# A change to a kernel

A Trainium2 kernel in Tile. Each change is traced through the code before it is run; then its result is given, and at the end why.

## The reference

~~~python
import math
import jax
import jax.numpy as jnp
from jax import lax
import numpy as np
D_MODEL = 1024
BATCH = 1
SEQ = 4096
DEPTH = 1
DEC_BATCH = 8
DEC_SEQ = 8
PAST_LEN = 4096
PAGE_SIZE = 128
HEAD_DIM = 64
ATTN_HEADS = D_MODEL // 128
KV_HEADS = max(1, ATTN_HEADS // 4)
Q_PER_KV = ATTN_HEADS // KV_HEADS
ATTN_DIM = ATTN_HEADS * HEAD_DIM
KV_DIM = KV_HEADS * HEAD_DIM
WINDOW = 128
ATTN_BLOCK = WINDOW
MEM_HEADS = 4
MEM_DIM = MEM_HEADS * HEAD_DIM
N_MEM = 256
CONV_DIM = D_MODEL - ATTN_DIM - MEM_DIM
CONV_W = 3
CONV_BUF = CONV_W - 1
MIX_DIM = CONV_DIM + ATTN_DIM + MEM_DIM
IN_DIM = 4 * CONV_DIM + 2 * ATTN_DIM + 2 * KV_DIM + 2 * MEM_DIM
RMS_EPS = 1e-6
kernel_name = "hymba_conv_swa_sink_memxattn_step"
def _rmsnorm(x, g):
    xf = x.astype(jnp.float32)
    r = lax.rsqrt(jnp.mean(xf * xf, axis=-1, keepdims=True) + RMS_EPS)
    return (xf * r).astype(x.dtype) * g
def _split_cols(z):
    sizes = (CONV_DIM, CONV_DIM, CONV_DIM, CONV_DIM,
             ATTN_DIM, KV_DIM, KV_DIM, ATTN_DIM, MEM_DIM, MEM_DIM)
    idx, acc = [], 0
    for s in sizes[:-1]:
        acc += s
        idx.append(acc)
    return jnp.split(z, idx, axis=-1)
def _sink_attend(q, k, v, sink, mask):
    s = jnp.einsum('...qkgd,...skd->...kgqs', q, k).astype(jnp.float32) * (HEAD_DIM ** -0.5)
    s = jnp.where(mask, s, -jnp.inf)
    sk = sink.astype(jnp.float32)[:, :, None]
    m = jnp.maximum(jnp.max(s, axis=-1), sk)
    p = jnp.exp(s - m[..., None])
    p = p / (jnp.sum(p, axis=-1) + jnp.exp(sk - m))[..., None]
    return jnp.einsum('...kgqs,...skd->...qkgd', p.astype(v.dtype), v)
def _window_prompt(q, k, v, sink):
    b, s = q.shape[0], q.shape[1]
    nb = s // ATTN_BLOCK
    qb = q.reshape(b, nb, ATTN_BLOCK, KV_HEADS, Q_PER_KV, HEAD_DIM)
    kb = k.reshape(b, nb, ATTN_BLOCK, KV_HEADS, HEAD_DIM)
    vb = v.reshape(b, nb, ATTN_BLOCK, KV_HEADS, HEAD_DIM)
    kk = jnp.concatenate([jnp.concatenate([jnp.zeros_like(kb[:, :1]), kb[:, :-1]], axis=1), kb], axis=2)
    vv = jnp.concatenate([jnp.concatenate([jnp.zeros_like(vb[:, :1]), vb[:, :-1]], axis=1), vb], axis=2)
    a = jnp.arange(ATTN_BLOCK)[:, None]
    j = jnp.arange(2 * ATTN_BLOCK)[None, :]
    diff = a + ATTN_BLOCK - j
    blk = jnp.arange(nb)[:, None, None]
    valid_key = (blk * ATTN_BLOCK + j[None] - ATTN_BLOCK) >= 0
    mask = (diff >= 0)[None] & (diff < WINDOW)[None] & valid_key
    o = _sink_attend(qb, kk, vv, sink, mask[None, :, None, None])
    return o.reshape(b, s, ATTN_DIM)
def _window_sample(q, k, v, buf_k, buf_v, sink):
    n, t = q.shape[0], q.shape[1]
    kk = jnp.concatenate([buf_k, k], axis=1)
    vv = jnp.concatenate([buf_v, v], axis=1)
    i = jnp.arange(t)[:, None]
    j = jnp.arange(WINDOW + t)[None, :]
    diff = i + WINDOW - j
    mask = (diff >= 0) & (diff < WINDOW)
    o = _sink_attend(q, kk, vv, sink, mask)
    return o.reshape(n, t, ATTN_DIM), kk[:, -WINDOW:], vv[:, -WINDOW:]
def _mem_attend(q, mk, mv):
    s = jnp.einsum('nthd,nmhd->nhtm', q, mk).astype(jnp.float32) * (HEAD_DIM ** -0.5)
    p = jax.nn.softmax(s, axis=-1)
    o = jnp.einsum('nhtm,nmhd->nthd', p.astype(mv.dtype), mv)
    return o.reshape(q.shape[0], q.shape[1], MEM_DIM)
def _layer(x, conv_buf, buf_k, buf_v, mem_k, mem_v, g_pre, g_post, w_in, conv_w, sink, w_out, prompt):
    n, t = x.shape[0], x.shape[1]
    h = _rmsnorm(x, g_pre)
    z = h @ w_in
    cb, cc, ch, cg, q, k, v, ag, mq, mg = _split_cols(z)
    u = cc * ch
    up = jnp.concatenate([conv_buf, u], axis=1)
    conv = conv_w[0] * up[:, 0:t] + conv_w[1] * up[:, 1:t + 1] + conv_w[2] * up[:, 2:t + 2]
    out_a = jax.nn.silu(cg) * cb * conv
    new_conv = up[:, -CONV_BUF:]
    q = q.reshape(n, t, KV_HEADS, Q_PER_KV, HEAD_DIM)
    k = k.reshape(n, t, KV_HEADS, HEAD_DIM)
    v = v.reshape(n, t, KV_HEADS, HEAD_DIM)
    sink_g = sink.reshape(KV_HEADS, Q_PER_KV)
    if prompt:
        o_b = _window_prompt(q, k, v, sink_g)
        new_k, new_v = k[:, -WINDOW:], v[:, -WINDOW:]
    else:
        o_b, new_k, new_v = _window_sample(q, k, v, buf_k, buf_v, sink_g)
    out_b = jax.nn.silu(ag) * o_b
    o_c = _mem_attend(mq.reshape(n, t, MEM_HEADS, HEAD_DIM), mem_k, mem_v)
    out_c = jax.nn.silu(mg) * o_c
    y = jnp.concatenate([out_a, out_b, out_c], axis=-1) @ w_out
    return x + _rmsnorm(y, g_post), new_conv, new_k, new_v
def setup_inputs(seed: int = 0) -> dict:
    key = jax.random.key(seed)
    ks = jax.random.split(key, 20)
    f32 = jnp.float32
    nrm = lambda k, shp, sc: jax.random.normal(k, shp, f32) * sc
    return {
        "x_prompt": nrm(ks[0], (BATCH, SEQ, D_MODEL), 1.0),
        "x_sample": nrm(ks[1], (DEC_BATCH, DEC_SEQ, D_MODEL), 1.0),
        "mem_prompt": nrm(ks[2], (BATCH, N_MEM, D_MODEL), 1.0),
        "cache_win_k": nrm(ks[3], (DEPTH, DEC_BATCH, WINDOW, KV_HEADS, HEAD_DIM), 1.0),
        "cache_win_v": nrm(ks[4], (DEPTH, DEC_BATCH, WINDOW, KV_HEADS, HEAD_DIM), 1.0),
        "state_conv": nrm(ks[5], (DEPTH, DEC_BATCH, CONV_BUF, CONV_DIM), 1.0),
        "cache_mem_k": nrm(ks[6], (DEPTH, DEC_BATCH, N_MEM, MEM_HEADS, HEAD_DIM), 1.0),
        "cache_mem_v": nrm(ks[7], (DEPTH, DEC_BATCH, N_MEM, MEM_HEADS, HEAD_DIM), 1.0),
        "norm_pre": 1.0 + nrm(ks[8], (DEPTH, D_MODEL), 0.05),
        "norm_post": 1.0 + nrm(ks[9], (DEPTH, D_MODEL), 0.05),
        "norm_mem": 1.0 + nrm(ks[10], (DEPTH, D_MODEL), 0.05),
        "w_in": nrm(ks[11], (DEPTH, D_MODEL, IN_DIM), D_MODEL ** -0.5),
        "conv_w": nrm(ks[12], (DEPTH, CONV_W, CONV_DIM), CONV_W ** -0.5),
        "attn_sinks": nrm(ks[13], (DEPTH, ATTN_HEADS), 0.5),
        "w_mem_kv": nrm(ks[14], (DEPTH, D_MODEL, 2 * MEM_DIM), D_MODEL ** -0.5),
        "w_out": nrm(ks[15], (DEPTH, MIX_DIM, D_MODEL), MIX_DIM ** -0.5),
    }
def reference(x_prompt, x_sample, mem_prompt, cache_win_k, cache_win_v, state_conv,
              cache_mem_k, cache_mem_v, norm_pre, norm_post, norm_mem, w_in, conv_w,
              attn_sinks, w_mem_kv, w_out):
    xp, xs = x_prompt, x_sample
    bp, m = mem_prompt.shape[0], mem_prompt.shape[1]
    wkp, wvp, cvp, mkp, mvp, wks, wvs, cvs = [], [], [], [], [], [], [], []
    for l in range(DEPTH):
        mkv = _rmsnorm(mem_prompt, norm_mem[l]) @ w_mem_kv[l]
        mk = mkv[..., :MEM_DIM].reshape(bp, m, MEM_HEADS, HEAD_DIM)
        mv = mkv[..., MEM_DIM:].reshape(bp, m, MEM_HEADS, HEAD_DIM)
        zero_buf = jnp.zeros((xp.shape[0], CONV_BUF, CONV_DIM), xp.dtype)
        xp, cb_p, k_p, v_p = _layer(xp, zero_buf, None, None, mk, mv, norm_pre[l], norm_post[l],
                                    w_in[l], conv_w[l], attn_sinks[l], w_out[l], True)
        xs, cb_s, k_s, v_s = _layer(xs, state_conv[l], cache_win_k[l], cache_win_v[l],
                                    cache_mem_k[l], cache_mem_v[l], norm_pre[l], norm_post[l],
                                    w_in[l], conv_w[l], attn_sinks[l], w_out[l], False)
        wkp.append(k_p); wvp.append(v_p); cvp.append(cb_p); mkp.append(mk); mvp.append(mv)
        wks.append(k_s); wvs.append(v_s); cvs.append(cb_s)
    return (xp, xs, jnp.stack(wkp), jnp.stack(wvp), jnp.stack(cvp), jnp.stack(mkp), jnp.stack(mvp),
            jnp.stack(wks), jnp.stack(wvs), jnp.stack(cvs))
_drawn_inputs = setup_inputs
def setup_inputs(seed=0):
    import zlib
    import numpy as np
    out = dict(_drawn_inputs(seed))
    spreads = {}
    factors = {'attn_sinks': 8.0}
    for name, (base, spread) in spreads.items():
        noise = np.random.default_rng([zlib.crc32(name.encode()), seed]).standard_normal(out[name].shape)
        drawn = base * np.exp(spread * noise) if base else spread * noise
        out[name] = jnp.asarray(drawn.astype(out[name].dtype))
    for name, factor in factors.items():
        out[name] = (out[name] * factor).astype(out[name].dtype)
    return out
~~~

## The kernel

This version passes the check below. Parts that the changes do not touch are left out, as marked.

~~~python
from contextlib import ExitStack
import concourse.bass as bass
import concourse.tile as tile
from concourse import mybir
from concourse.masks import make_identity
from concourse._compat import with_exitstack
F32 = mybir.dt.float32
F32R = mybir.dt.float32r
U8 = mybir.dt.uint8
AF = mybir.ActivationFunctionType
ALU = mybir.AluOpType
AX = mybir.AxisListType
P = 128
D = 1024
KT = D // P
KH = KT // 2
HD = 64
NS = 64
NB = 8
NT = 4096 + NS
HW = 260
NBLK = NT // (2 * HW)
CT = 256
NCH = 4096 // CT
EPS = 1e-6
SCALE = 0.125
NEG = -3.0e38
PRODUCTS = (("A11", "B11"), ("A12", "B21"), ("S2", "T2"), ("S3", "T3"), ("S1", "T1"), ("S4", "B22"), ("A22", "T4"))
NP_ = len(PRODUCTS)
PHASES = (((8, 9), (14, 15), (16, 17), (12, 13)), ((0, 1), (2, 3), (4, 5), (6, 7)), ((10, 11), (18, 19), (20, 21)))
PLAIN_BLOCKS = 2
def f(ap):
    return ap.bitcast(F32)
@with_exitstack
def hybrid_layer(ctx: ExitStack, tc: tile.TileContext, a: dict):
    nc = tc.nc
    TE, V, S, G, DMA = nc.tensor, nc.vector, nc.scalar, nc.gpsimd, nc.sync
    const = ctx.enter_context(tc.tile_pool(name="const", bufs=1))
    tiny = ctx.enter_context(tc.tile_pool(name="tiny", bufs=3))
    gpre = const.tile([P, KT], F32, name="gpre")
    S.dma_start(gpre, a["gpre"])
    ident = const.tile([P, P], F32, name="ident")
    make_identity(nc, ident)
    ones = const.tile([P, P], F32, name="ones")
    G.memset(ones, 1.0)
    mhalf = const.tile([P, 8], F32, name="mhalf")
    G.memset(mhalf, -0.5)
    gmem = const.tile([P, KT], F32, name="gmem")
    convw = const.tile([P, 2, 3], F32, name="convw")
    zs = const.tile([P, 14, NS], F32, name="zs")
    mix_s = const.tile([P, 8, NS], F32, name="mix_s")
    rowd = [tc.dram_tile([2 * HW], F32, name=f"rowd{b}") for b in range(NBLK)]
    hd = [{o: tc.dram_tile([P, KH, HW], F32, name=f"hd{b}_{o}") for o in ("B12", *(o for _, o in PRODUCTS))}
          for b in range(NBLK)]
    sd = {}
# ... lines 56 to 58 left out
    wa = ctx.enter_context(tc.tile_pool(name="wa", bufs=3 * NP_))
    pa = ExitStack()
    wb_stack = ExitStack()
    wb = wb_stack.enter_context(tc.tile_pool(name="wb", bufs=NP_, side="right"))
    psa = ExitStack()
    hxp = pa.enter_context(tc.tile_pool(name="hx", bufs=6))
    hp = pa.enter_context(tc.tile_pool(name="hp", bufs=2))
# ... lines 66 to 68 left out
    def z_pool(where, name, w=2):
        return where.enter_context(tc.tile_pool(name=name, bufs=1))
    def open_phase(ph):
        nonlocal tp, natp, pa2, pa1
        if ph == 0:
            z = [z_pool(kept_z, f"z{n}") for n in range(4)]
            natp = own.enter_context(tc.tile_pool(name="nat", bufs=2))
# ... lines 76 to 80 left out
        else:
            tp = own.enter_context(tc.tile_pool(name="t2", bufs=6))
            z = [z_pool(own, n) for n in ("z8", "z9", "y0", "y1", "z10", "y2")]
            zp[2], zp[1] = [z[0], z[1], z[4]], [z[2], z[3], z[5]]
        if ph < 2:
            tp = own.enter_context(tc.tile_pool(name=f"t{ph}", bufs=(7, 9)[ph]))
        if ph != 1:
            psa.close()
            pa2 = psa.enter_context(tc.tile_pool(name=f"pa{ph}", bufs=2, space=bass.MemoryType.PSUM))
            if ph == 2:
                pa1 = psa.enter_context(tc.tile_pool(name="pa1", bufs=1, space=bass.MemoryType.PSUM))
    tp = natp = pa2 = pa1 = None
    def accumulator(i, w, name):
        if w == 2:
            return pa2.tile([P, 2, 512], F32, tag="xy"[i % 2], name=name, bufs=2 if pa1 is None else 1)
        return pa1.tile([P, 1, 512], F32, tag="xy"[i % 2], name=name)
    def z_tile(w, name):
        pool = zp[w].pop(0)
        used[w].append(pool)
        return pool.tile([P, w, 2, HW], F32, tag="z", name=name)
    def z_done(order):
        for w in zp:
            zp[w] += [used[w][i] for i in order if i < len(used[w])]
            used[w] = []
    late = []
    def flush():
        for fn in late:
            fn()
        late.clear()
    store_queue = [G]
    def store(dst, src):
        if store_queue[0] is G:
            G.dma_start(dst, src)
        else:
            late.append(lambda: DMA.dma_start(dst, src))
    def temp(name):
        return tp.tile([P, 2 * HW if 1 in zp else 2 + 2 * HW], F32, tag="t", name=name)
    def w_slot(qi, name):
        return (wa if qi < 3 else wb).tile([P, 2, 512], F32R, tag="w", name=name)
    def w_raw(pair, o):
        return a["w_in"][pair[int(o[1]) - 1]][:, 512 * (int(o[2]) - 1) : 512 * int(o[2])]
    def w_split(w, raw):
        copy = S.copy(w[:, 0], raw)
        if store_queue[0] is DMA:
            tc.keep_in_program_order(copy)
        V.tensor_tensor(w[:, 1], raw, f(w[:, 0]), op=ALU.subtract)
    def w_load(ph, qi, o, queue=DMA):
        pair = PHASES[ph][qi]
        raw = temp(f"wr{ph}_{qi}{o}")[:, :512]
        queue.dma_start(raw, w_raw(pair, o) if o[0] == "A" else sd[pair][o])
        return raw
# ... lines 132 to 140 left out
            V.tensor_tensor(t["A22"], s1, t["A11"], op=ALU.subtract)
# ... lines 142 to 146 left out
            V.tensor_tensor(t["A12"], t["A12"], t["A22"], op=ALU.subtract)
            keep("S4", t["A12"])
    sums_of = {}
    def to_dram(pair):
        sd[pair] = {}
        def keep(o, t):
            sd[pair][o] = tc.dram_tile([P, 512], F32, name=f"sd{pair[0]}{o}")
            store(sd[pair][o], t)
        return keep
    def x_load(b, o, parts=KH):
        kh, g0 = int(o[1]) - 1, (2 * b + int(o[2]) - 1) * HW
        t = hxp.tile([P, KH, HW], F32, tag="hx", name=f"xl{b}{o}")
        g = g0
        while g < g0 + HW:
            src, off, n = (a["xt0"], g, 320) if g < 320 else (a["xt"][(g - 320) // 384], (g - 320) % 384, 384)
            w = min(n - off, g0 + HW - g)
            for k in range(0, KH, parts):
                DMA.dma_start(t[:, k : k + parts, g - g0 : g - g0 + w], src[:, KH * kh + k : KH * kh + k + parts, off : off + w])
            g += w
        return t
    RG = 104
    rows = {}
    nat, sq, after_nat = {}, [0], [14]
    row_loads, row_spreads = [], {}
    def rows_load(b, again=False):
        rows[b] = (temp(f"rb{b}")[:, : 2 * HW] if again else natp.tile([P, 2 * HW], F32, tag="rb", name=f"rb{b}"))
        DMA.dma_start(rows[b], rowd[b].partition_broadcast(P))
    def row_load(j):
        if j < 5 * NBLK:
            g = RG * j - NS
            if 2 <= j < 10 or 12 <= j < 14:
                t = (wa if j < 7 or j == 12 else wb).tile([P, 2, 512], F32, tag="w", name=f"nat{j}")
                t = nat[j] = t.rearrange("p a n -> p (a n)")
            else:
                t = nat[j] = natp.tile([P, D], F32, tag="nat", name=f"nat{j}")
            if g < 0:
                DMA.dma_start(t[:NS], a["x_s"])
                DMA.dma_start(t[NS:RG], a["x_p"][: RG - NS, :])
            else:
                DMA.dma_start(t[:RG], a["x_p"][g : g + RG, :])
    def row_step():
        j = sq[0]
# ... lines 189 to 191 left out
        if i == 0:
            nat["r"] = tiny.tile([P, 8], F32, tag="r", name=f"r{b}", bufs=2)
        r, t = nat["r"], nat.pop(j)
        S.activation(t[:RG], t[:RG], AF.Square, accum_out=r[:RG, i : i + 1])
        if j in (10, 11) or j >= 14:
            row_loads.append(after_nat[0])
            after_nat[0] += 1
        sq[0] += 1
        if i == 4:
            G.tensor_scalar(r[:RG, 0:5], r[:RG, 0:5], 1.0 / D, EPS, op0=ALU.mult, op1=ALU.add)
            G.tensor_tensor(r[:RG, 0:5], r[:RG, 0:5], mhalf[:RG, 0:5], op=ALU.pow)
            if b == PLAIN_BLOCKS:
                nat["first"] = r
                return
            G.dma_start(rowd[b].rearrange("(i p) -> p i", p=RG), r[:RG, 0:5])
            row_spreads[b] = 2 if b < PLAIN_BLOCKS else 4
    def rows_diag():
        t = nat["diag"]
        for i in range(5):
            V.tensor_scalar(t[:, RG * i : RG * (i + 1)], ident[:RG, :RG], nat["first"][:RG, i : i + 1], None, op0=ALU.mult)
    def rows_place():
        nat["diag"] = natp.tile([P, D], F32, tag="nat", name="diag")[:RG, : 2 * HW]
    def rows_product():
        acc = pa2.tile([P, 2, 512], F32, tag="y", name="rows_y", bufs=2)[:, :, :HW]
        for half in range(2):
            TE.matmul(acc[:, half], ones[:RG], nat["diag"][:, HW * half : HW * half + HW], start=True, stop=True)
        rows[PLAIN_BLOCKS] = natp.tile([P, 2 * HW], F32, tag="rb", name="rb_first")
        S.copy(rows[PLAIN_BLOCKS].rearrange("p (a n) -> p a n", a=2), acc)
    def row_queue():
        for j in row_loads:
            row_load(j)
        row_loads.clear()
        for b in [b for b, n in row_spreads.items() if n == 1]:
            rows_load(b)
        for b in list(row_spreads):
            row_spreads[b] -= 1
            if row_spreads[b] == 0:
                del row_spreads[b]
    def gain_of(o, k):
        kk = KH * (int(o[1]) - 1) + k
        return gpre[:, kk : kk + 1]
    def gain(x, o):
        for k in range(KH):
            S.mul(x[:, k], x[:, k], gain_of(o, k))
    def scale(x, b, o):
        rb = rows[b][:, HW * (int(o[2]) - 1) : HW * int(o[2])]
        V.tensor_tensor(x, x, rb.unsqueeze(1).to_broadcast([P, KH, HW]), op=ALU.mult)
        if b >= PLAIN_BLOCKS or o != "B12":
            store(hd[b][o], x)
    def t_sum(ph, b, o):
        ops = xs[ph, b]
        if o in ("T1", "T2"):
            ops[o] = hxp.tile([P, KH, HW], F32, tag="hx", name=f"x{ph}_{b}{o}")
            x, y = ("B12", "B11") if o == "T1" else ("B22", "T1")
        else:
            x, y = ("B22", "B12") if o == "T3" else ("B21", "T2")
            ops[o] = ops["B12"] if o == "T3" else ops["B21"]
        ins = V.tensor_tensor(ops[o], ops[x], ops[y], op=ALU.subtract)
        if ph == 1:
            if store_queue[0] is DMA:
                tc.keep_in_program_order(ins)
            store(hd[b][o], ops[o])
    def split(src, name):
        hi = hp.tile([P, KH, HW], F32R, tag="hi", name=f"hi{name}")
        lo = hp.tile([P, KH, HW], F32R, tag="lo", name=f"lo{name}")
        S.copy(hi, src)
        V.tensor_tensor(lo, src, f(hi), op=ALU.subtract)
        return hi, lo
    def product(w, h, bank, first=True, last=True):
        i = 0
        for k in range(KH):
            ks = slice(k * P, (k + 1) * P)
            for l, r in ((w[:, 0, ks], h[0][:, k]), (w[:, 0, ks], h[1][:, k]), (w[:, 1, ks], h[0][:, k])):
                TE.matmul(bank[:, :HW], l, r, start=first and i == 0, stop=last and i == 3 * KH - 1)
                i += 1
# ... lines 267 to 285 left out
    def flat(z):
        return z.rearrange("p a n -> p (a n)")
    def tokens(b):
        return slice(2 * HW * b, 2 * HW * (b + 1))
# ... lines 290 to 300 left out
        V.tensor_tensor(lo, z, f(hi), op=ALU.subtract)
        store(f(qd[0, idx, :, tokens(b)]), f(hi))
        store(f(qd[1, idx, :, tokens(b)]), f(lo))
    def finish_v(b, z):
        t = temp(f"v{b}")[:, : 2 * HW]
        S.copy(t, flat(z))
        if b == 0:
            S.copy(zs[:, 5, :], t[:, :NS])
        if b == NBLK - 1:
            store(a["o_vp"], t[:, 2 * HW - P :])
        store(vd[:, tokens(b)], t)
    def finish_gate(b, z, idx, zsi):
        z = flat(z)
        th = temp(f"th{b}_{idx}")[:, : 2 * HW]
        S.activation(th, z, AF.Tanh, scale=0.5)
        V.scalar_tensor_tensor(th, th, 1.0, z, op0=ALU.add, op1=ALU.mult)
        if b == 0:
            V.tensor_copy(zs[:, zsi, :], th[:, :NS])
        store(md[idx, :, tokens(b)], th)
    ub_prev, us_of = [None, None], []
    def us_load():
        for ct in range(2):
            us_of.append(tiny.tile([P, NB, 10], F32, tag="us", name=f"us{ct}", bufs=2))
            DMA.dma_start(us_of[ct][:, :, 0:2], a["convst"][ct])
    def finish_conv_gate(b, ct, zg):
        zg = flat(zg)
        th = temp(f"cth{b}_{ct}")[:, : 2 * HW]
        S.activation(th, zg, AF.Tanh, scale=0.5)
        V.scalar_tensor_tensor(zg, th, 1.0, zg, op0=ALU.add, op1=ALU.mult)
    def finish_conv(b, ct, zc, zh, zg, zb):
# ... lines 331 to 334 left out
        V.scalar_tensor_tensor(zg, zb, 0.5, zg, op0=ALU.mult, op1=ALU.mult)
# ... lines 336 to 345 left out
        ub_prev[ct] = tiny.tile([P, 2], F32, tag=f"tail{ct}", name=f"tail{b}_{ct}", bufs=2)
# ... lines 347 to 349 left out
        acc = temp(f"cacc{b}_{ct}")[:, :n]
        parts = [(ub, acc[:, ns:n], m, None)]
# ... lines 352 to 360 left out
        V.tensor_tensor(acc, acc, zg, op=ALU.mult)
# ... lines 362 to 365 left out
        jobs = []
# ... lines 367 to 389 left out
    def h_load(i):
        if i < len(steps) and steps[i][0] == 2:
            ph, b, p = steps[i]
            o = PRODUCTS[p][1]
            t = hxp.tile([P, KH, HW], F32, tag="hx", name=f"x{ph}_{b}{o}")
            DMA.dma_start(t, hd[b][o])
            xs.setdefault((ph, b), {})[o] = t
    def h_split(i):
        if i < len(steps):
            ph, b, p = steps[i]
            o = PRODUCTS[p][1]
            hs[i] = split(xs[ph, b][o], f"{ph}_{b}{o}")
    def x_of(ph, b, o, parts=KH):
        if ph == 0 or b < PLAIN_BLOCKS:
            t = x_load(b, o, parts)
        else:
            t = hxp.tile([P, KH, HW], F32, tag="hx", name=f"x{ph}_{b}{o}")
            DMA.dma_start(t, hd[b][o])
        xs.setdefault((ph, b), {})[o] = t
    def x_gain(ph, b, o):
        if ph == 0 or b < PLAIN_BLOCKS:
            gain(xs[ph, b][o], o)
    def x_scale(ph, b, o):
        if ph == 0 or b < PLAIN_BLOCKS:
            scale(xs[ph, b][o], b, o)
    def x_ready(ph, b, o):
        x_gain(ph, b, o)
        x_scale(ph, b, o)
    def next_block(ph, b, p):
# ... lines 419 to 421 left out
        jobs = []
        if nph < 2:
            jobs += {0: "B11", 3: "B21 B12", 4: "B22"} .get(p, "").split() if ph == 0 else \
                    {0: "B11", 3: "B21", 4: "B12", 5: "B22"}.get(p, "").split()
            jobs = [load(o) for o in jobs]
        if p < 3 and ph == 0:
            jobs.append(lambda: t_sum(ph, b, f"T{p + 2}"))
        if ph == 0:
            jobs.append(row_queue)
            if 1 <= p < 6:
                jobs.append(row_step)
        if p == 1 and nph == 1 and nb < PLAIN_BLOCKS:
            jobs.append(lambda: rows_load(nb, nb > 0))
        if nph < 2:
            jobs += [ready(o) for o in {4: "B11", 5: "B21 B12", 6: "B22"}.get(p, "").split()]
            if p == 6:
                jobs.append(lambda: t_sum(nph, nb, "T1"))
        return jobs
    PLAIN = (("A21", "B11", "x"), ("A11", "B11", "y"), ("A22", "B21", "x"), ("A12", "B21", "y"),
             ("A21", "B12", "x"), ("A11", "B12", "y"), ("A22", "B22", "x"), ("A12", "B22", "y"))
    raw0, zz, pending, h0, kept = {}, {}, {}, {}, {}
    def x_split(b, o, meanwhile=lambda: None):
        x = xs[0, b][o]
        h0[b, o] = hi, lo = [hp.tile([P, KH, HW], F32R, tag=n, name=f"{n}0_{b}{o}") for n in ("hi", "lo")]
        for k in range(KH):
            if k == 1:
                meanwhile()
            g = gain_of(o, k)
            S.mul(hi[:, k], x[:, k], g)
            V.scalar_tensor_tensor(lo[:, k], x[:, k], g, f(hi[:, k]), op0=ALU.mult, op1=ALU.subtract)
    def first_w(o, *qs):
        for q in qs or range(4):
            raw0[q, o] = w_load(0, q, o, S if o == "A21" else DMA)
    def first_fill(o, q, raw=None):
        ws[0, q, o] = w_slot(q, f"w0_{q}{o}")
        w_split(ws[0, q, o], raw0.pop((q, o)) if raw is None else raw)
    def first_sums(q, k):
        def again(o):
            t, w = temp(f"wa{q}{o}")[:, :512], ws[0, q, o]
            V.tensor_tensor(t, f(w[:, 0]), f(w[:, 1]), op=ALU.add)
            return t
# ... lines 463 to 472 left out
            V.tensor_tensor(t12, t12, again("S2") if q == 3 else kept[q, "S2"], op=ALU.subtract)
    def first_fills(q, *os):
        for o in os:
            first_fill(o, q, kept[q, o])
    def z_rows(b, row):
        def one(z):
            z = z.rearrange("p a b n -> p a (b n)")
            V.tensor_tensor(z, z, rows[b].unsqueeze(1).to_broadcast([P, 2, 2 * HW]), op=ALU.mult)
        return [lambda z=zz[b][q][row]: one(z) for q in range(2)]
    def plain_jobs(b, s):
        gains = lambda b, *os: [lambda o=o: x_gain(0, b, o) for o in os]
        scales = lambda b, *os: [lambda o=o: x_scale(0, b, o) for o in os]
        parts = lambda b, o: [lambda: x_split(b, o)]
        fill = lambda o: [lambda q=q: first_fill(o, q) for q in range(4)]
        sums = lambda q, k: [lambda: first_sums(q, k)]
        fills = lambda q, *os: [lambda o=o: first_fills(q, o) for o in os]
        done = lambda b, row: finish(0, b, zz[b], row)
        row = [row_step]
        return {
            (0, 0): lambda: [*fill("A11"), *parts(0, "B21")],
            (0, 1): lambda: fill("A22"),
            (0, 2): lambda: [*fill("A12"), *parts(0, "B12"), *row],
            (0, 3): lambda: [*sums(0, 0), *row, *sums(0, 1), *fills(0, "S2"), *row],
            (0, 4): lambda: [*parts(0, "B22"), *fills(0, "S3", "S1"), *row, *fills(0, "S4"), *row],
            (0, 5): lambda: [*sums(1, 0), *row, *sums(1, 1), *fills(1, "S2", "S3"), *row],
            (0, 6): lambda: [*parts(1, "B11"), *row, *fills(1, "S1", "S4"), *sums(3, 0), *row],
            (0, 7): lambda: [*row, *fills(3, "S2", "S3")],
            (1, 0): lambda: [*parts(1, "B21"), *z_rows(0, 1), *row, *row],
            (1, 1): lambda: [*z_rows(0, 0), *done(0, 1), *row, *row],
            (1, 2): lambda: [*parts(1, "B12"), *row, rows_place, *done(0, 0), *fills(3, "S1")],
            (1, 3): lambda: [lambda: rows_diag(), *sums(2, 0), *row],
            (1, 4): lambda: [lambda: rows_product(), *parts(1, "B22"), *sums(2, 1), *fills(2, "S2"),
                             *gains(2, "B11", "B21"), *row],
            (1, 5): lambda: [*fills(2, "S3", "S1", "S4"), *scales(2, "B11"), *row],
            (1, 6): lambda: [*gains(2, "B12"), *scales(2, "B21", "B12"), *row],
            (1, 7): lambda: [lambda: h_split(0), *gains(2, "B22"), *scales(2, "B22"), lambda: t_sum(0, 2, "T1"), *row,
                             *z_rows(1, 1)],
        }[b, s]()
    def plain_loads(b, s):
        if s + b == 0:
            first_w("A22")
        for j in {(0, 0): (0,), (0, 1): (1,), (0, 2): (2, 3, 4), (0, 3): (5, 6, 7), (0, 4): (8, 9, 10), (0, 5): (11,),
                  (0, 7): (12, 13)}.get((b, s), ()):
            row_load(j)
        if (b, s) == (0, 1):
            first_w("A12")
        for nb, o in {(0, 1): [(0, "B12")], (0, 2): [(0, "B22")], (0, 3): [(1, "B11")], (0, 4): [(1, "B21")],
                      (0, 6): [(1, "B12")], (0, 7): [(1, "B22")], (1, 1): [(2, "B11")], (1, 2): [(2, "B21")],
                      (1, 4): [(2, "B12")], (1, 5): [(2, "B22")]}.get((b, s), ()):
            x_of(0, nb, o)
        row_queue()
    def plain_block(b):
        banks, zz[b] = {}, [[None, None], [None, None]]
# ... lines 526 to 548 left out
    S.mul(tiny.tile([P, 8], F32, tag="mx", name="table"), mhalf, 1.0)
# ... lines 550 to 552 left out
    for _ in range(9):
# ... lines 554 to 569 left out
    mss = const.tile([P, 4], F32, name="mss")
    third = {}
    def third_start():
        keep = right.enter_context(tc.tile_pool(name="memkv", bufs=1, side="right"))
        third["mk"] = keep.tile([P, 2, 4, 256], F32R, name="mk")
        third["mkv"] = keep.tile([P, 2, 512], F32, name="mkv")
        sink, nsink = (keep.tile([P, 8], F32, name=n) for n in ("sink", "nsink"))
        third["sink"], third["nsink"] = sink, nsink
        wmask = third["wmask"] = keep.tile([P, 2, P], U8, name="wmask")
        negs = third["negs"] = keep.tile([P, 2, P], F32, name="negs")
# ... lines 580 to 584 left out
        third["pre"] = pre_stack.enter_context(tc.tile_pool(name="pre", bufs=1, side="right"))
        third["mem"] = mem_stack.enter_context(tc.tile_pool(name="mem", bufs=3, side="right"))
        third["ps"] = psa.enter_context(tc.tile_pool(name="psm", bufs=2, space=bass.MemoryType.PSUM))
        tc.keep_in_program_order(DMA.dma_start(gmem, a["gmem"]))
    def mem_load(k):
        xm = third["mem"].tile([P, 256], F32, tag="xm", name=f"xm{k}")
        DMA.dma_start(xm, a["memt"][:, k, :])
        wm = third["mem"].tile([P, 512], F32, tag="wm", name=f"wm{k}")
        DMA.dma_start(wm, a["wmem"][:, k, :])
        third[k] = xm, wm
    def mem_row_sums(i):
        m, c = divmod(i, 2)
        t = temp(f"mnat{i}")[:, :512]
        DMA.dma_start(t, a["mem_n"][m * P : (m + 1) * P, 512 * c : 512 * c + 512])
        S.activation(t, t, AF.Square, accum_out=mss[:, i : i + 1])
    def mem_rms():
        V.tensor_tensor(mss[:, 0:4:2], mss[:, 0:4:2], mss[:, 1:4:2], op=ALU.add)
        V.tensor_scalar(mss[:, 0:4:2], mss[:, 0:4:2], 1.0 / D, EPS, op0=ALU.mult, op1=ALU.add)
        G.tensor_tensor(mss[:, 0:4:2], mss[:, 0:4:2], mhalf[:, 0:2], op=ALU.pow)
    def mem_product(k):
        if k == 0:
            third["acc"] = [third["ps"].tile([P, 512], F32, tag="m", name=f"mem_acc{m}") for m in range(2)]
        xm, wm = third.pop(k)
        S.mul(xm, xm, gmem[:, k : k + 1])
        for m in range(2):
            TE.matmul(third["acc"][m], xm[:, m * P : (m + 1) * P], wm, start=k == 0, stop=k == KT - 1)
    def mem_out():
        for m in range(2):
            o = third["mkv"][:, m, :]
            V.tensor_scalar(o, third["acc"][m], mss[:, 2 * m : 2 * m + 1], None, op0=ALU.mult)
            store(a["o_memk"][m * P : (m + 1) * P, :], o[:, 0:256])
            store(a["o_memv"][m * P : (m + 1) * P, :], o[:, 256:512])
    def mem_keys():
        mk, mkv = third["mk"], third["mkv"]
        t = third["ps"].tile([P, 512], F32, tag="m", name="mkt").rearrange("p (j m k) -> p j m k", j=2, m=2)
# ... lines 620 to 631 left out
        jobs = []
# ... lines 633 to 651 left out
    def next_load(nph, q, o, dst=None):
        if dst is None:
            raws[q, o] = w_load(nph, q, o)
        else:
            raws[q, o] = dst
            DMA.dma_start(dst, w_raw(PHASES[nph][q], o) if o[0] == "A" else sd[PHASES[nph][q]][o])
    def next_fill(nph, q, o):
        ws[nph, q, o] = w_slot(q, f"w{nph}_{q}{o}")
        w_split(ws[nph, q, o], raws.pop((q, o)))
    def next_loads(o, rows_place=False):
        jobs = []
        for h in range(2):
            def pair(h=h):
                t = natp.tile([P, D], F32, tag="nat", name=f"wn{h}{o}") if rows_place else None
                for j in range(2):
                    next_load(1, 2 * h + j, o, t[:, 512 * j : 512 * j + 512] if rows_place else None)
            jobs.append(pair)
        return jobs
    def next_fills(o):
        return [lambda q=q: next_fill(1, q, o) for q in range(4)]
    wo, wo_raw = [[None, None] for _ in range(KT)], {}
    def wo_load(j):
        k, h = divmod(j, 2)
        wo_raw[j] = temp(f"wor{j}")[:, :512]
        DMA.dma_start(wo_raw[j], a["w_out"][k][:, 512 * h : 512 * h + 512])
    def wo_split(j):
        k, h = divmod(j, 2)
        wo[k][h] = wa.tile([P, 2, 512], F32R, tag="w", name=f"wo{k}_{h}")
        w_split(wo[k][h], wo_raw.pop(j))
    last = NBLK - 1
    SWITCH = {(0, last - 1, 6): lambda: next_loads("A11", True),
              (0, last, 1): lambda: [*next_fills("A11"), *next_loads("A12"), *next_loads("S2", True)],
              (0, last, 3): lambda: [*next_fills("A12"), *next_fills("S2")],
              (1, 0, 0): lambda: next_loads("S3"),
              (1, 0, 1): lambda: next_loads("S1"),
              (1, 0, 2): lambda: [*next_fills("S3"), *next_loads("S4")],
              (1, 0, 3): lambda: [*next_fills("S1"), *next_loads("A22")],
              (1, 0, 4): lambda: next_fills("S4"),
              (1, 0, 5): lambda: next_fills("A22")}
# ... lines 691 to 761 left out
    def open_attention():
# ... lines 763 to 767 left out
        ps = ctx.enter_context(tc.tile_pool(name="ps", bufs=1, space=bass.MemoryType.PSUM))
        mixp = ctx.enter_context(tc.tile_pool(name="mixp", bufs=2))
        vp = att.enter_context(tc.tile_pool(name="vp", bufs=5))
        wp = att.enter_context(tc.tile_pool(name="wp", bufs=3))
        xp = att.enter_context(tc.tile_pool(name="xp", bufs=2))
        kp = att.enter_context(tc.tile_pool(name="kp", bufs=1))
        qp = att.enter_context(tc.tile_pool(name="qp", bufs=1))
    ps = mixp = qp = wp = xp = vp = kp = yp = None
    att = ctx.enter_context(ExitStack())
    def psum(tag, name):
        return ps.tile([P, 512], F32, tag=tag, name=name, bufs={"z": 3, "s": 2, "t": 2}.get(tag, 1))
    class Pipe:
        def __init__(self):
            self.waiting, self.new, self.first, self.second, self.third = [], [], [], [], []
        def add(self, pair):
            left, right, both = pair
            self.waiting += [(left, None), (right, both)]
        def start(self):
            for both in self.third:
                both()
            self.third, self.second = [], self.first
            for u, both in self.second:
                next(u, None)
                if both is not None:
                    self.third.append(both)
            self.first, self.new = self.new, []
            if self.waiting:
                self.new = [self.waiting.pop(0)]
                next(self.new[0][0])
        def drain(self):
            while self.waiting or self.new or self.first or self.third:
                self.start()
    def both_values(o, left, right):
        n = len(left)
        for i in range(n):
            for half, steps in enumerate((left, right)):
                v, p = steps[i]
                cs = slice(64 * half, 64 * half + 64)
                TE.matmul(o[cs], v[:, cs], p, start=i == 0, stop=i == n - 1, tile_position=(0, 64 * half))
    class Chunk:
        def __init__(self, c):
            self.c = c
            self.t0 = NS + CT * c
            self.ts = slice(self.t0, self.t0 + CT)
        def place(self, odd):
            return third["pre"] if self.c == 0 else odd if self.c % 2 else qp
        def load_keys(self):
            c, t0 = self.c, self.t0
            self.kst = self.place(kp).tile([P, 4, P + CT], F32R, tag="k", name=f"kst{c}")
            lo = P if c == 0 else 0
            if c == 0:
                G.memset(f(self.kst[:, :, 0:P]), 0.0)
            for kvh in range(2):
                for half in range(2):
                    G.dma_start(self.kst[half * 64 : half * 64 + 64, 2 * kvh : 2 * kvh + 2, lo:],
                                  qd[:, 0, kvh * 64 : kvh * 64 + 64, t0 - P + lo : t0 + CT].rearrange("a p n -> p a n"))
            self.vT = self.place(kp).tile([P, CT], F32, tag="vT", name=f"vT{c}")
            DMA.dma_start(self.vT, vd[:, self.ts])
        def load_queries(self):
            self.q = self.place(qp).tile([P, 12, CT], F32R, tag="q" if self.c == 0 or self.c % 2 else "q2", name=f"q{self.c}")
            for part in range(2):
                for hh in range(2):
                    half = hh if part == 0 else 1 - hh
                    G.dma_start(self.q[half * 64 : half * 64 + 64, hh::2, :],
                                  qd[part, 1:7, hh * 64 : hh * 64 + 64, self.ts].rearrange("j p n -> p j n"))
        def load_mix(self):
            self.mix = (yp if self.c % 3 == 2 else mixp).tile([P, KT, CT], F32, tag="mix", name=f"mix{self.c}", bufs=1 if self.c % 3 == 2 else 2)
            DMA.dma_start(self.mix, md[:, :, self.ts].rearrange("k p n -> p k n"))
        def values(self, vt_prev):
            self.vts = [vt_prev]
            for i in range(2):
                t = psum("t", f"vtp{self.c}_{i}")
                TE.transpose(t[:, 0:P], self.vT[:, i * P : i * P + P], ident)
                vt = vp.tile([P, P], F32, tag="v", name=f"vt{self.c}_{i}")
                S.copy(vt, t[:, 0:P])
                self.vts.append(vt)
        def pairs(self):
            w, x = [self.window_pair(i) for i in range(2)], [self.cross_pair(i) for i in range(2)]
            return [*w, *x] if self.c == 0 else [w[0], x[0], w[1], x[1]]
        def cross_pair(self, j):
            pts = [[], []]
            def both():
                o = psum("pv", f"xo{self.c}_{j}")[:, :CT]
                both_values(o, *([(third["mkv"][:, kt, 256 + j * P : 256 + (j + 1) * P], pts[hh][kt]) for kt in range(2)]
                                 for hh in range(2)))
                gate = self.mix[:, 2 + j, :]
                V.tensor_tensor(gate, gate, o, op=ALU.mult)
            return *(self.cross_unit(2 * j + hh, pts[hh]) for hh in range(2)), both
        def cross_unit(self, h, pts):
            c, nb = self.c, CT // P
            q = self.q[:, h]
            p = xp.tile([P, nb, 256], F32, tag="p", name=f"xp{c}_{h}")
            mx, nm, den, rd = (tiny.tile([P, 4], F32, tag=n, name=f"x{n}{c}_{h}") for n in ("mx", "nm", "den", "rd"))
# ... lines 861 to 872 left out
            for kt in range(2):
# ... lines 874 to 876 left out
                pt = xp.tile([P, CT], F32, tag="xpt", name=f"xpt{c}_{h}_{kt}", bufs=6)
                (S.copy if kt else V.tensor_copy)(pt, t[:, :CT])
                pts.append(pt)
        def window_pair(self, i):
            steps = [[], []]
            def both():
                o = psum("pv", f"wo{self.c}_{i}")
                both_values(o, *steps)
                gate = self.mix[:, 4:8, i * P : i * P + P]
                V.tensor_tensor(gate, gate, o.rearrange("p (h q) -> p h q", h=4), op=ALU.mult)
            return *(self.window_unit(i, kvh, steps[kvh]) for kvh in range(2)), both
        def window_unit(self, i, kvh, steps):
            b = 2 * self.c + i
            first = b == 0
            sm = wp.tile([P, 4, P], F32, tag="sm", name=f"sm{b}_{kvh}", bufs=2)
# ... lines 892 to 900 left out
            mx = tiny.tile([P, 4], F32, tag="mx", name=f"wmx{b}_{kvh}")
            V.tensor_reduce(mx, sm, axis=AX.X, op=ALU.max)
            nm = tiny.tile([P, 4], F32, tag="nm", name=f"wnm{b}_{kvh}")
            V.scalar_tensor_tensor(nm, mx, -SCALE, third["nsink"][:, 4 * kvh : 4 * kvh + 4], op0=ALU.mult, op1=ALU.min)
            es = tiny.tile([P, 4], F32, tag="es", name=f"wes{b}_{kvh}")
            V.tensor_tensor(es, nm, third["sink"][:, 4 * kvh : 4 * kvh + 4], op=ALU.add)
            S.activation(es, es, AF.Exp)
            den = tiny.tile([P, 4], F32, tag="den", name=f"wden{b}_{kvh}")
# ... lines 909 to 912 left out
            rd = tiny.tile([P, 4], F32, tag="rd", name=f"wrd{b}_{kvh}")
# ... lines 914 to 916 left out
            yield 1
            t = psum("t", f"wt{b}_{kvh}")
            for hh in range(4):
                TE.transpose(t[:, hh * P : (hh + 1) * P], sm[:, hh, :], ident)
            pt = wp.tile([P, 512], F32, tag="pt", name=f"wpt{b}_{kvh}")
            S.copy(pt, t)
            p3 = pt.rearrange("p (h q) -> p h q", h=4)
            if not first:
                pv = wp.tile([P, 512], F32, tag="pv", name=f"wpv{b}_{kvh}")
                G.affine_select(pv.rearrange("p (h q) -> p h q", h=4), p3, pattern=[[0, 4], [-1, P]], compare_op=ALU.is_gt,
                                fill=0.0, base=0, channel_multiplier=1)
                steps.append((self.vts[i], pv))
            G.affine_select(p3, p3, pattern=[[0, 4], [1, P]], compare_op=ALU.is_ge, fill=0.0, base=0, channel_multiplier=-1)
            steps.append((self.vts[i + 1], pt))
    pipe = Pipe()
    def chunk_load(c):
        if c < NCH:
            chunks[c] = Chunk(c)
            chunks[c].load_keys()
            chunks[c].load_queries()
    def transpose_to(dst, srcs, name):
        t = psum("t", name)
        off = 0
        for s_, r in srcs:
            TE.transpose(t[:r, off : off + P], s_, ident)
            off += P
        S.copy(dst, t[: srcs[0][1], :off])
    def sample_mem(sp, bh):
        nb = NB // 2
        km = sp.tile([P, 2, nb, 256], F32, tag="km", name=f"skm{bh}")
        vm = sp.tile([P, 2, nb, 256], F32, tag="vm", name=f"svm{bh}")
# ... lines 948 to 951 left out
        qb = sp.tile([P, 2, nb, 32], F32, tag="qb", name=f"sqm{bh}")
# ... lines 953 to 964 left out
        mx, nm, den, rd = (tiny.tile([P, 4], F32, tag=n, name=f"sm{n}{bh}") for n in ("mx", "nm", "den", "rd"))
        V.tensor_reduce(mx[:, 0:1], s, axis=AX.X, op=ALU.max)
        V.tensor_scalar(nm[:, 0:1], mx[:, 0:1], -SCALE, None, op0=ALU.mult)
        p = sp.tile([P, 256], F32, tag="p", name=f"smp{bh}")
        S.activation(p, s, AF.Exp, bias=nm[:, 0:1], scale=SCALE, accum_out=den[:, 0:1])
# ... lines 970 to 972 left out
        pt = sp.tile([P, 2, P], F32, tag="pt", name=f"smpt{bh}")
# ... lines 974 to 981 left out
        on = sp.tile([P, 256], F32, tag="on", name=f"smon{bh}")
# ... lines 983 to 996 left out
    def sample_window(sp):
        kc = sp.tile([P, NB, P], F32, name="skc")
        vc = sp.tile([P, NB, P], F32, name="svc")
        DMA.dma_start(kc, a["cwk"])
        DMA.dma_start(vc, a["cwv"])
        msk = sp.tile([P, 4, 192], U8, name="smask")
        neg = sp.tile([P, 4, 192], F32, name="sneg")
        DMA.dma_start(neg, a["smask"])
        scol = sp.tile([P, 2], F32, name="scol")
        DMA.dma_start(scol[:, 0:1], a["sinkcol"])
        qb = sp.tile([P, NB, 64], F32, name="sqw")
# ... lines 1008 to 1017 left out
        vn = sp.tile([64, P], F32, name="svn")
        transpose_to(vn, [(zs[:, 5, :], 64)], "svnt")
        sm = sp.tile([P, 4, 192], F32, name="ssm")
        for half in range(2):
# ... lines 1022 to 1032 left out
        mx = tiny.tile([P, 4], F32, tag="mx", name="swmx")
        V.tensor_reduce(mx, sm, axis=AX.X, op=ALU.max)
        nm = tiny.tile([P, 4], F32, tag="nm", name="swnm")
        V.tensor_scalar(nm, mx, -SCALE, scol[:, 1:2], op0=ALU.mult, op1=ALU.min)
        es = tiny.tile([P, 4], F32, tag="es", name="swes")
        S.activation(es, nm, AF.Exp, bias=scol[:, 0:1])
        den = tiny.tile([P, 4], F32, tag="den", name="swden")
        for i in range(4):
            S.activation(sm[:, i, :], sm[:, i, :], AF.Exp, bias=nm[:, i : i + 1], scale=SCALE, accum_out=den[:, i : i + 1])
        V.tensor_tensor(den, den, es, op=ALU.add)
        rd = tiny.tile([P, 4], F32, tag="rd", name="swrd")
# ... lines 1044 to 1047 left out
        pt = sp.tile([P, 4, P], F32, name="swpt")
        transpose_to(pt.rearrange("p a b -> p (a b)"), [(sm[:, i, 0:P], P) for i in range(4)], "swt0")
        ptn = sp.tile([64, 4, P], F32, name="swptn")
# ... lines 1051 to 1071 left out
    for c in range(2):
# ... lines 1073 to 1075 left out
        for i in range(8 * c, 8 * c + 8):
# ... lines 1077 to 1080 left out
            if i == 9:
                pre_stack.close()
                yp = ctx.enter_context(tc.tile_pool(name="yp", bufs=2, side="right"))
# ... lines 1084 to 1086 left out
    gpost = wa.tile([P, 2, 512], F32, tag="w", name="gpost").rearrange("p a n -> p (a n)")
    DMA.dma_start(gpost, a["gpost"].partition_broadcast(P))
    G.tensor_scalar(gpost, gpost, float(D) ** 0.5, None, op0=ALU.mult)
    class Block:
        def __init__(self, b):
            self.b, self.m = b, NS if b == 32 else P
        def load(self):
            b, m = self.b, self.m
            self.xr = yp.tile([P, D], F32, tag="xr", name=f"xr{b}")
            DMA.dma_start(self.xr[:m], a["x_s"] if b == 32 else a["x_p"][b * P : (b + 1) * P, :])
        def split(self):
            parts = lambda n: wa.tile([P, 2, 512], F32R, tag="w", name=n).rearrange("p a (b n) -> p (a b) n", n=P)
# ... lines 1099 to 1110 left out
        def run(self, last, start):
            b, m = self.b, self.m
            yn = yp.tile([P, D], F32, tag="yn", name=f"yn{b}", bufs=1)
            dst = a["o_ys"] if b == 32 else a["o_yp"][b * P : (b + 1) * P, :]
            st = tiny.tile([P, 4], F32, tag="ms", name=f"yst{b}")
# ... lines 1116 to 1146 left out
    def run(i, start):
        if i + 1 < len(blocks) and blocks[i + 1].b != 32:
            blocks[i + 1].split()
        if i + 2 < len(blocks):
            blocks[i + 2].load()
        if blocks[i].b == 32:
            blocks[i].split()
        blocks[i].run(i == len(blocks) - 1, start)
# ... lines 1155 to 1159 left out
        def start(c=c, n=n):
            pipe.start()
            n[0] += 1
            if n[0] == 1:
                chunk_load(c + 1)
            if n[0] == 5 and c + 1 < NCH:
                chunks[c + 1].load_mix()
# ... lines 1167 to 1171 left out
    sm = ctx.enter_context(tc.tile_pool(name="smem", bufs=1))
    sw = ctx.enter_context(tc.tile_pool(name="swin", bufs=1))
    mem_parts, window_parts = [sample_mem(sm, 0), sample_mem(sm, 1)], sample_window(sw)
    def start():
        next(window_parts, None)
        for _ in range(2):
            if mem_parts and next(mem_parts[0], 1) == 1:
                mem_parts.pop(0)
# ... lines 1180 to 1184 left out
    for _ in window_parts:
# ... lines 1186 to 1188 left out
_OUTS = {
# ... lines 1190 to 1193 left out
def _layout(np, i):
    x_p = i["x_prompt"][0]
    x_s = i["x_sample"].reshape(64, 1024)
    def tr(x):
        return x.T.reshape(8, 128, -1).transpose(1, 0, 2)
# ... lines 1199 to 1216 left out
    rows = np.concatenate([cat(256), 768 + cat(256)] + [256 + q for q in pair])
# ... lines 1218 to 1225 left out
    o["sinkcol"] = np.tile(np.repeat(i["attn_sinks"][0], 8), 2).reshape(128, 1)
# ... lines 1227 to 1236 left out
    row = np.arange(128)
# ... lines 1238 to 1245 left out
def kernel(**inputs):
# ... lines 1247 to 1254 left out
    for name, arr in lay.items():
        arrays[f"in_{name}"] = arr
        args[name] = nc.dram_tensor(f"in_{name}", arr.shape, _mybir.dt.from_np(arr.dtype), kind="ExternalInput").ap()
    for name, shape in _OUTS.items():
        args[name] = nc.dram_tensor(name, shape, _mybir.dt.float32, kind="ExternalOutput").ap()
# ... lines 1260 to 1264 left out
    def new_rows(i):
        return kn[:, i].reshape(2, 64, 8, 8).transpose(2, 3, 0, 1)
# ... lines 1267 to 1281 left out
~~~

## The check

Each version is built for the chip and then run in the instruction-level simulator with its race detector on. The run must end, and the outputs must be finite and agree with the reference within bounds. A version can fail by a data race, a semaphore race, a deadlock, NaN or inf, wrong values, a read of memory that it has not written, or a refusal by the build. The simulator fills memory that was never written with NaN and refuses most reads of bytes that still belong to an earlier tile. Tile gives a tile its slot at its first write; tiles of one tag take their slots in the order in which the code first writes them, while other ready work may be reordered; a deadlock over slots is found when the kernel is built. The race detector takes semaphore waits and drains, with what follows from them, as order. Queue order serves between TensorE's matmuls and transposes, except in the row-tile case below; on another engine it does not order a compute instruction's write after an earlier compute instruction's read, whatever the distance. It also counts as data races, when nothing orders them, two engines on one PSUM bank and 32-partition quadrant, reads included; two matmuls from different row tiles of one tiling mode into one bank and quadrant; and two Pool instructions in which different Q7 cores both read or both write the same 16 partitions, the cores being counted from each operand's start partition. A wait on an engine's compute instruction covers its earlier compute instructions. Most reads of SBUF or PSUM bytes last written under another tensor's name are refused, padding included.

## Change 1, to the kernel above

~~~diff
--- before.py
+++ after.py
@@ -48,7 +48,8 @@
     gmem = const.tile([P, KT], F32, name="gmem")
     convw = const.tile([P, 2, 3], F32, name="convw")
     zs = const.tile([P, 14, NS], F32, name="zs")
-    mix_s = const.tile([P, 8, NS], F32, name="mix_s")
+    diag = const.tile([P, 2 * HW], F32, name="mix_s")
+    mix_s = diag[:, : 8 * NS].rearrange("p (k n) -> p k n", n=NS)
     rowd = [tc.dram_tile([2 * HW], F32, name=f"rowd{b}") for b in range(NBLK)]
     hd = [{o: tc.dram_tile([P, KH, HW], F32, name=f"hd{b}_{o}") for o in ("B12", *(o for _, o in PRODUCTS))}
           for b in range(NBLK)]
@@ -190,7 +191,7 @@
             return
         b, i = divmod(j, 5)
         if i == 0:
-            nat["r"] = tiny.tile([P, 8], F32, tag="r", name=f"r{b}", bufs=2)
+            nat["r"] = tiny.tile([P, 8], F32, tag="r", name=f"r{b}", bufs=3)
         r, t = nat["r"], nat.pop(j)
         S.activation(t[:RG], t[:RG], AF.Square, accum_out=r[:RG, i : i + 1])
         if j in (10, 11) or j >= 14:
@@ -200,23 +201,20 @@
         if i == 4:
             G.tensor_scalar(r[:RG, 0:5], r[:RG, 0:5], 1.0 / D, EPS, op0=ALU.mult, op1=ALU.add)
             G.tensor_tensor(r[:RG, 0:5], r[:RG, 0:5], mhalf[:RG, 0:5], op=ALU.pow)
-            if b == PLAIN_BLOCKS:
-                nat["first"] = r
+            if b in (0, PLAIN_BLOCKS):
+                nat["factors"] = r
                 return
             G.dma_start(rowd[b].rearrange("(i p) -> p i", p=RG), r[:RG, 0:5])
             row_spreads[b] = 2 if b < PLAIN_BLOCKS else 4
     def rows_diag():
-        t = nat["diag"]
         for i in range(5):
-            V.tensor_scalar(t[:, RG * i : RG * (i + 1)], ident[:RG, :RG], nat["first"][:RG, i : i + 1], None, op0=ALU.mult)
-    def rows_place():
-        nat["diag"] = natp.tile([P, D], F32, tag="nat", name="diag")[:RG, : 2 * HW]
-    def rows_product():
-        acc = pa2.tile([P, 2, 512], F32, tag="y", name="rows_y", bufs=2)[:, :, :HW]
+            V.tensor_scalar(diag[:RG, RG * i : RG * (i + 1)], ident[:RG, :RG], nat["factors"][:RG, i : i + 1], None, op0=ALU.mult)
+    def rows_product(b):
+        acc = pa2.tile([P, 2, 512], F32, tag="y", name=f"rows_y{b}", bufs=2)[:, :, :HW]
         for half in range(2):
-            TE.matmul(acc[:, half], ones[:RG], nat["diag"][:, HW * half : HW * half + HW], start=True, stop=True)
-        rows[PLAIN_BLOCKS] = natp.tile([P, 2 * HW], F32, tag="rb", name="rb_first")
-        S.copy(rows[PLAIN_BLOCKS].rearrange("p (a n) -> p a n", a=2), acc)
+            TE.matmul(acc[:, half], ones[:RG], diag[:RG, HW * half : HW * half + HW], start=True, stop=True)
+        rows[b] = natp.tile([P, 2 * HW], F32, tag="rb", name=f"rb{b}")
+        S.copy(rows[b].rearrange("p (a n) -> p a n", a=2), acc)
     def row_queue():
         for j in row_loads:
             row_load(j)
@@ -427,7 +425,7 @@
         if p < 3 and ph == 0:
             jobs.append(lambda: t_sum(ph, b, f"T{p + 2}"))
         if ph == 0:
-            jobs.append(row_queue)
+            jobs.insert(0, row_queue)
             if 1 <= p < 6:
                 jobs.append(row_step)
         if p == 1 and nph == 1 and nb < PLAIN_BLOCKS:
@@ -496,12 +494,12 @@
             (0, 4): lambda: [*parts(0, "B22"), *fills(0, "S3", "S1"), *row, *fills(0, "S4"), *row],
             (0, 5): lambda: [*sums(1, 0), *row, *sums(1, 1), *fills(1, "S2", "S3"), *row],
             (0, 6): lambda: [*parts(1, "B11"), *row, *fills(1, "S1", "S4"), *sums(3, 0), *row],
-            (0, 7): lambda: [*row, *fills(3, "S2", "S3")],
-            (1, 0): lambda: [*parts(1, "B21"), *z_rows(0, 1), *row, *row],
+            (0, 7): lambda: [lambda: rows_diag(), *row, *fills(3, "S2", "S3")],
+            (1, 0): lambda: [lambda: rows_product(0), *parts(1, "B21"), *z_rows(0, 1), *row, *row],
             (1, 1): lambda: [*z_rows(0, 0), *done(0, 1), *row, *row],
-            (1, 2): lambda: [*parts(1, "B12"), *row, rows_place, *done(0, 0), *fills(3, "S1")],
+            (1, 2): lambda: [*parts(1, "B12"), *row, *done(0, 0), *fills(3, "S1")],
             (1, 3): lambda: [lambda: rows_diag(), *sums(2, 0), *row],
-            (1, 4): lambda: [lambda: rows_product(), *parts(1, "B22"), *sums(2, 1), *fills(2, "S2"),
+            (1, 4): lambda: [lambda: rows_product(2), *parts(1, "B22"), *sums(2, 1), *fills(2, "S2"),
                              *gains(2, "B11", "B21"), *row],
             (1, 5): lambda: [*fills(2, "S3", "S1", "S4"), *scales(2, "B11"), *row],
             (1, 6): lambda: [*gains(2, "B12"), *scales(2, "B21", "B12"), *row],
@@ -681,13 +679,13 @@
     last = NBLK - 1
     SWITCH = {(0, last - 1, 6): lambda: next_loads("A11", True),
               (0, last, 1): lambda: [*next_fills("A11"), *next_loads("A12"), *next_loads("S2", True)],
-              (0, last, 3): lambda: [*next_fills("A12"), *next_fills("S2")],
-              (1, 0, 0): lambda: next_loads("S3"),
-              (1, 0, 1): lambda: next_loads("S1"),
-              (1, 0, 2): lambda: [*next_fills("S3"), *next_loads("S4")],
-              (1, 0, 3): lambda: [*next_fills("S1"), *next_loads("A22")],
-              (1, 0, 4): lambda: next_fills("S4"),
-              (1, 0, 5): lambda: next_fills("A22")}
+              (0, last, 3): lambda: [*next_fills("A12"), *next_fills("S2"), *next_loads("S3")],
+              (0, last, 5): lambda: next_fills("S3"),
+              (1, 0, 0): lambda: next_loads("S1"),
+              (1, 0, 1): lambda: next_loads("S4"),
+              (1, 0, 2): lambda: [*next_fills("S1"), *next_loads("A22")],
+              (1, 0, 3): lambda: next_fills("S4"),
+              (1, 0, 4): lambda: next_fills("A22")}
     def input_projection():
         for i, (ph, b, p) in enumerate(steps):
             if ph > 0 and b == 0 and p == 0:
@@ -922,7 +920,7 @@
             S.copy(pt, t)
             p3 = pt.rearrange("p (h q) -> p h q", h=4)
             if not first:
-                pv = wp.tile([P, 512], F32, tag="pv", name=f"wpv{b}_{kvh}")
+                pv = wp.tile([P, 512], F32, tag="pv", name=f"wpv{b}_{kvh}", bufs=2)
                 G.affine_select(pv.rearrange("p (h q) -> p h q", h=4), p3, pattern=[[0, 4], [-1, P]], compare_op=ALU.is_gt,
                                 fill=0.0, base=0, channel_multiplier=1)
                 steps.append((self.vts[i], pv))
~~~

### Trace

1. The diff, hunk by hunk.
 - `mix_s` becomes a view of the first 512 columns of a const tile `diag` [128, 520], which keeps the name "mix_s".
 - Tag "r" goes from 2 to 3 slots.
 - `row_step`: block 0 now takes the early return that only block 2 had, into `nat["factors"]`. The `rowd[b]` store and the `row_spreads` entry come after that return.
 - `rows_diag` writes `diag`, `rows_place` is gone, and `rows_product(b)` serves blocks 0 and 2 through PSUM tag "y" and SBUF tag "rb".
 - `next_block` puts `row_queue` first in its jobs.
 - `plain_jobs`: `rows_diag` is added at (0,7), `rows_product(0)` at (1,0).
 - `SWITCH`: the phase 1 weight loads and fills move earlier, S3 into phase 0.
 - Window tag "pv" goes from 3 slots to 2.

2. Does sharing bytes between `diag` and `mix_s` clash? `rows_diag` writes rows 0:104, columns 0:520, in five pieces of 104. The matmuls read `diag[:RG, 0:260]` and `[260:520]`, the same 104 rows, so every byte read is written first. Phase 0 covers column pairs (8,9), (14,15), (16,17), (12,13), which are gates, keys and values. Its printed finishers write `zs`, `md`, `vd` and `qd`, never `mix_s`. The conv pairs come in phase 1. Both views belong to one tile under one name, so Tile tracks any later overwrite. Growth is 32 bytes. The view `(k n)` with n=64 gives [128, 8, 64], the old shape.

3. Which factors does each `rows_diag` see? Counting `row_step` calls:
 - (0,2) runs j=0, (0,3) runs 1 and 2, (0,4) runs 3 and 4, (0,5) runs 5 and 6, (0,6) runs 7 and 8, (0,7) runs 9.
 - (1,0) runs 10 and 11, (1,1) runs 12 and 13, (1,2) runs 14.
 
 Block 0 finishes at j=4 and sets `nat["factors"]` to r0. The next setting is j=14 for block 2. At (0,7) `rows_diag` therefore reads r0, and at (1,3) it reads r2. r0 must outlive the allocation of r1 at j=5; three slots cover r0, r1 and r2. The guard lines of `row_step` are left out, but the count fits the printed loads.

4. Is `rows[0]` ready for its first reader? At (1,0) the list is `rows_product(0), *parts(1, "B21"), *z_rows(0, 1)`. `z_rows` looks up `rows[b]` only when the lambda runs, after `rows_product(0)` has set it. The copy writes all 520 columns of `rb0` from both halves of `acc`. The matmul is fp32 into one 2 KiB bank per half, and ScalarE may read PSUM. Each half starts its own group in its own bank, so by the Trainium skill's PSUM page neither `first_mm` clears the other's bits.

5. Does tag "rb" run short? The order is rb0 at (1,0), then rb1. `row_spreads[1]` is set to 2 by j=9, drops to 1 in the row queue of (1,0), and the load is written at (1,1). rb2 follows at (1,4). By then the last plain use of rb0 was `z_rows(0, 0)` at (1,1). Two slots suffice. `diag` is rewritten at (1,3) after the (1,0) matmuls, an ordering Tile supplies.

6. With block 0 no longer going through DRAM, who else reads `rowd[0]`? The only printed store is
 `G.dma_start(rowd[b].rearrange("(i p) -> p i", p=RG), r[:RG, 0:5])`,
 and for b=0 the line `if b in (0, PLAIN_BLOCKS): ... return` leaves before it. The printed readers are calls of `rows_load`, which does `DMA.dma_start(rows[b], rowd[b].partition_broadcast(P))`.
 - One caller is `row_queue`, over `row_spreads`. Block 0 has no entry there now, so that caller is closed for b=0.
 - The other is in `next_block`: `if p == 1 and nph == 1 and nb < PLAIN_BLOCKS: jobs.append(lambda: rows_load(nb, nb > 0))`. The diff shows this line as context and leaves it alone.

7. Running that caller by hand: NBLK is 4160 / 520 = 8. The line that sets `nph` and `nb` is left out, but by its name and use the block after (0,7) is (1,0). At ph=0, b=7, p=1 that gives nph=1, nb=0, and 0 < 2, so `rows_load(0, False)` runs. It allocates a fresh `rb0` in `natp` and fills it from `rowd[0]`. For block 1 `rowd[1]` was stored at j=9. Block 2 was already a non-storing block, yet `nb < 2` excludes it, which is why the old early return was safe for 2. Block 0 is not excluded.

8. Could another line fill `rowd[0]`, or could the load be harmless? `rowd` appears in the printed code only at its creation, in `row_step` and in `rows_load`. Blocks 0 and 1 are plain, and `x_of` reloads raw x for them in phase 1. `x_scale` has `if ph == 0 or b < PLAIN_BLOCKS: scale(...)`, and `scale` multiplies by `rows[b]`, replaced by this load. The 520 values are thus needed by the phase 1 products of block 0. The correct `rows[0]` from step 4 is overwritten in the dictionary before then. The DMA reads 520 DRAM floats that no instruction has written, on any schedule; the simulator holds NaN there.

9. The SWITCH move: S3 temps are loaded at (0,7,3) after the A12 and S2 fills in the same list, and filled at (0,7,5), inside phase 0. Four temps of seven are held over p=4. Product 3 of the last block has used the old S3 weights before p=5, so w slots are free. Later entries only shift by one step. `input_projection` is left out, and nothing printed breaks.

10. The "pv" cut: in `Pipe.start` one unit per call takes its second stage. A left unit writes pv at one call, its right unit at the next, and `both` runs at the head of the call after, before any new pv. Two are live at most, and the third write waits only on matmuls already issued. No cycle arises.

11. Putting `row_queue` first only moves loads earlier within a step; nat tiles are popped by earlier row steps.

12. Weighing: the one finding is the load of `rowd[0]` in phase 0, block 7, p=1, whose only store the new early return skips. It is certain rather than schedule-dependent. The forecast is a read of never-written DRAM. NaN in the phase 1 outputs is the second way it could be reported, since the bytes are NaN and flow through `scale`.

Verdict before the run: it reads memory that it has not written, or goes out of bounds (chance of passing: 4 in 100).

### Result

The version produced NaN or inf.

~~~text
NonfiniteError: rowd0_78 has 66560 nan elements, 100%
~~~

## Trying a fix

Steps 6 to 8 found this fault: `rowd0_78` is `rowd[0]`, and 66560 elements, 100%, are its 520 never-stored values broadcast to 128 partitions by `rows_load(0, False)`. This repair restores the block 0 store while leaving its early load out of `row_spreads`.

~~~diff
--- before.py
+++ after.py
@@ -204,7 +204,9 @@
             if b in (0, PLAIN_BLOCKS):
                 nat["factors"] = r
+            if b == PLAIN_BLOCKS:
                 return
             G.dma_start(rowd[b].rearrange("(i p) -> p i", p=RG), r[:RG, 0:5])
-            row_spreads[b] = 2 if b < PLAIN_BLOCKS else 4
+            if b > 0:
+                row_spreads[b] = 2 if b < PLAIN_BLOCKS else 4
     def rows_diag():
         for i in range(5):
~~~

All 520 factors of block 0 now reach `rowd[0]` at j=4, long before the phase 1 load, while the first use still goes through `rows_product(0)`. Block 2 still returns early. The store adds only a read of r0, with no tile and no space, and Tile orders its accesses. The remaining risk is a second fault hidden by the NaN, in the moved weight loads, the shared `diag` or the smaller "pv" ring. Chance of passing: 87 in 100.

The patched version passed the check.

The run confirms that the row of block 0 has to be stored as long as `rows_load(0, False)` reads it for phase 1, and shows no second fault behind the NaN; on a chip the patched version was not run. The patch cures the fault. It gives up only the skipped store: block 0 still takes its phase 0 row from `rows_product(0)`. No run tested the `b > 0` hunk alone, so its need is not proven.

## Why change 1 failed

The deciding rule is the check's: memory never written is filled with NaN.

In the passing kernel only block 2 returned early. Block 0 stored its row, and `nb < PLAIN_BLOCKS` kept block 2 from being reloaded.

A chip would be harmed too: `scale` would multiply block 0's phase 1 inputs by whatever that DRAM held (not run).

The trace in hindsight. The cause forecast was right. Steps 6 to 8 decided it.

Step 12 is off on how the fault is reported. It says "The forecast is a read of never-written DRAM" and ranks NaN second, "in the phase 1 outputs". The message is a NonfiniteError, raised on `rowd0_78` itself.

Step 7 inferred `nph` and `nb`, which left-out lines set; the failing and the passing run bear it out. Steps 3 and 9 also touch left-out lines. The patched version keeps the `diag` view, the "r" and "pv" slots and the moved `SWITCH` loads, which settles those doubts for the simulator only.

To carry over. When an early return is widened to skip a store to DRAM, list every later load of that buffer, including those for a later phase on lines the change leaves alone, and test their conditions with the newly skipped index.
